# A change to a kernel

A Trainium2 kernel in raw Bass. Each change is traced through the code before it is run; then its result is given, and at the end why.

## The inputs

From the reference program:

~~~python
D_MODEL = 1024
BATCH = 1
SEQ = 512
DEPTH = 2
CHUNK = 64
GLA_HEADS = 4
GLA_DK = 64
GLA_DV = 128
GLA_GATE_RANK = 16
GLA_TAU = 16.0
SB_HEADS = 8
SB_DIM = 64
SB_BLOCK = 128
C_HEADS = 16
C_KV_HEADS = 4
C_DIM = 64
SWA_WINDOW = 128
N_WIN_CHUNKS = SWA_WINDOW // CHUNK
T5_BUCKETS = 32
T5_MAX_DIST = 128
D_FF = 2816
CONV_WIDTH = 3
EPS = 1e-6
AB_SPLITS = [GLA_HEADS * GLA_DK, GLA_HEADS * GLA_DK, GLA_HEADS * GLA_DV,
             GLA_HEADS * GLA_DV, GLA_GATE_RANK,
             SB_HEADS * SB_DIM, SB_HEADS * SB_DIM, SB_HEADS * SB_DIM]
AB_IN = sum(AB_SPLITS)
AB_OUT_IN = GLA_HEADS * GLA_DV + SB_HEADS * SB_DIM
C_SPLITS = [C_HEADS * C_DIM, C_KV_HEADS * C_DIM, C_KV_HEADS * C_DIM]
C_IN = sum(C_SPLITS)
kernel_name = "hybrid_gla_stickbreak_swa_convffn"
_drawn_inputs = setup_inputs
def setup_inputs(seed: int = 0) -> dict:
    key = jax.random.key(seed)
    ks = jax.random.split(key, 20)
    n_even = (DEPTH + 1) // 2
    n_odd = DEPTH // 2
    f32 = jnp.float32
    def w(k, shape, fan_in):
        return jax.random.normal(k, shape, f32) * fan_in ** -0.5
    def gain(k, shape):
        return 1.0 + 0.05 * jax.random.normal(k, shape, f32)
    return {
        "x": jax.random.normal(ks[0], (BATCH, SEQ, D_MODEL), f32),
        "norm_mix": gain(ks[1], (DEPTH, D_MODEL)),
        "norm_ffn": gain(ks[2], (DEPTH, D_MODEL)),
        "norm_final": gain(ks[3], (D_MODEL,)),
        "ab_w_in": w(ks[4], (n_even, D_MODEL, AB_IN), D_MODEL),
        "ab_w_gate2": w(ks[5], (n_even, GLA_GATE_RANK, GLA_HEADS * GLA_DK), GLA_GATE_RANK),
        "ab_b_gate": 0.1 * jax.random.normal(ks[6], (n_even, GLA_HEADS * GLA_DK), f32),
        "ab_gla_norm": gain(ks[7], (n_even, GLA_HEADS * GLA_DV)),
        "ab_w_out": w(ks[8], (n_even, AB_OUT_IN, D_MODEL), AB_OUT_IN),
        "c_w_qkv": w(ks[9], (n_odd, D_MODEL, C_IN), D_MODEL),
        "c_sinks": 0.5 * jax.random.normal(ks[10], (n_odd, C_HEADS), f32),
        "c_w_out": w(ks[11], (n_odd, C_HEADS * C_DIM, D_MODEL), C_HEADS * C_DIM),
        "rel_bias": 0.5 * jax.random.normal(ks[12], (T5_BUCKETS, C_HEADS), f32),
        "ffn_w_up": w(ks[13], (DEPTH, D_MODEL, 2 * D_FF), D_MODEL),
        "ffn_conv_w": w(ks[14], (DEPTH, CONV_WIDTH, 2 * D_FF), CONV_WIDTH),
        "ffn_conv_b": 0.01 * jax.random.normal(ks[15], (DEPTH, 2 * D_FF), f32),
        "ffn_w_down": w(ks[16], (DEPTH, D_FF, D_MODEL), D_FF),
    }
def setup_inputs(seed=0):
    import zlib
    import numpy as np
    out = dict(_drawn_inputs(seed))
    spreads = {}
    factors = {'ab_b_gate': 2.734, 'c_sinks': 8.0, 'ffn_conv_b': 5.589}
    for name, (base, spread) in spreads.items():
        noise = np.random.default_rng([zlib.crc32(name.encode()), seed]).standard_normal(out[name].shape)
        drawn = base * np.exp(spread * noise) if base else spread * noise
        out[name] = __import__('jax').numpy.asarray(drawn.astype(out[name].dtype))
    for name, factor in factors.items():
        out[name] = (out[name] * factor).astype(out[name].dtype)
    return out
~~~

## The kernel

This version passes the check below. Parts that the changes do not touch are left out, as marked.

~~~python
from contextlib import ExitStack
import numpy as np
import concourse.bass as bass
from concourse import mybir
F32 = mybir.dt.float32
F32R = mybir.dt.float32r
BF16 = mybir.dt.bfloat16
ACT = mybir.ActivationFunctionType
ALU = mybir.AluOpType
AX = mybir.AxisListType
P = 128
T = 512
D = 1024
KC = D // P
TT = T // P
LAYERS = 2
CHUNK = 64
NCH = T // CHUNK
# ... lines 19 to 22 left out
CH, CKV, CD = 16, 4, 64
# ... lines 24 to 27 left out
RAW = 4
SPL = 2
UC = KC * P
MIX0 = ([("qb", 0), ("kb", 0)] + [("vb", i) for i in range(4)]
        + [("qb", 1), ("kb", 1), ("kg", 0), ("kg", 1), ("kg", 2), ("qb", 2), ("kb", 2), ("qb", 3)]
# ... lines 33 to 39 stand in the diff
DN = (6, 6, 5, 5)
DOFF = (0, 6, 12, 17)
U_OUT0 = N0
U_UP0 = U_OUT0 + KC
U_DN0 = U_UP0 + UP
U_MIX1 = U_DN0 + 4 * KC
U_OUT1 = U_MIX1 + N1
U_UP1 = U_OUT1 + KC
U_DN1 = U_UP1 + UP
U_END = U_DN1 + 4 * KC
def parts_of(units):
    return [("unit", u, (q, q + 1)) for u in units for q in range(8)]
def joined(seq):
    out = []
    for step in seq:
        if out and step[0] == "unit" == out[-1][0] and step[1] == out[-1][1]:
            out[-1] = ("unit", step[1], (out[-1][2][0], step[2][1]))
        else:
            out.append(step)
    return out
# ... lines 60 to 66 left out
def mix0_order():
    def unit(name, i=0):
        return parts_of([MIX0.index((name, i))])
    def ev(name, i=0):
        return [(name, i, None)]
    def cut(name, i, *steps):
        parts, at = [], 0
        for q, step in zip(steps[::2], steps[1::2]):
            parts += unit(name, i)[at:q] + ev(step)
# ... lines 76 to 78 left out
    seq = q[:4] + k[:4] + ev("sq", 0) + q[4:] + ev("sq", 1) + k[4:]
    seq += unit("vb", 0) + ev("ssq") + cut("vb", 1, 6, "rinv")
    seq += cut("vb", 2, 4, "z", 6, "z_exp") + ev("z_ln") + cut("vb", 3, 4, "z_soft")
    fill = sum((parts_of([u]) for u in range(6, N0)), [])
    for at, name, i in reversed(GLA_AT):
        fill[at:at] = ev(name, i)
    def take(n):
        got = []
        while fill and (n or fill[0][0] != "unit"):
            n -= fill[0][0] == "unit"
            got.append(fill.pop(0))
        return got
    seq += take(SB_PARTS[0][0]) + ev("sfx")
    for h in range(1, SH):
        before, to_exp, to_ln, to_soft, to_sfx = SB_PARTS[h]
        pair_before = ev("pv", h // 2 - 1) if h % 2 == 0 else []
        seq += take(before) + ev("z", h) + pair_before + take(to_exp) + ev("z_exp", h) + take(to_ln) + ev("z_ln", h)
        seq += take(to_soft) + ev("z_soft", h) + take(to_sfx) + ev("sfx", h)
    seq += take(SB_PARTS[SH][0]) + ev("pv", SH // 2 - 1) + take(len(fill))
    seq = with_splits(seq)
    seq += [("out", 0, (4, 5, 6)), ("out", 1, (4, 5, 6)), ("out", 0, (7,)), ("out", 1, (7,)),
            ("out", 0, (0, 1, 2, 3)), ("out", 1, (0, 1, 2, 3))]
    return joined(seq)
def with_splits(seq):
    out = []
    for step in seq:
        out.append(step)
        if step[0] == "unit" and step[2][1] == 8:
            out.append(("split", step[1], None))
    return out
SW_SPLIT = (4, 4, 4, 4, 4, 4, 4, 4, 4)
SW_PARTS = ((2, 2, 1, 8), (0, 2, 1, 9), (0, 2, 1, 6), (0, 2, 1, 6), (0, 2, 1, 7), (0, 2, 1, 6), (4, 2))
def mix1_order():
    def ev(name, i=0):
        return [(name, i, None)]
    def whole(u):
        return parts_of([u]) + ev("split", u)
    seq = whole(0) + ev("ssq") + whole(1) + parts_of([2])[:3] + ev("rinv") + parts_of([2])[3:]
    fill = []
    for u in range(3, N1):
        fill += parts_of([u])[:SW_SPLIT[u - 3]] + ev("split", u - 1) + parts_of([u])[SW_SPLIT[u - 3]:]
    fill += ev("split", N1 - 1)
    def take(n):
        got = []
        while fill and (n or fill[0][0] != "unit"):
            n -= fill[0][0] == "unit"
            got.append(fill.pop(0))
        return got
    for n in range(6):
# ... lines 128 to 140 stand in the diff
S_SINK = S_CONV + LAYERS * UP * 4
S_END = S_SINK + CH // 2
ZOFF = (0, 512, 1024, 896)
ZW = (512, 384, 256, 128)
ZN = 1280
def trunk(nc, xT, w_mix0, w_mix1, w_up, w_down, small, wg2, bias, out):
    ctx = ExitStack()
    with ctx:
# ... lines 149 to 153 left out
        h_hi = sb("h_hi", [P, KC, T], F32R)
        h_lo = sb("h_lo", [P, KC, T], F32R)
        w_raw = [sb(f"w_raw{r}", [P, UC]) for r in range(RAW)]
        w_hi = [sb(f"w_hi{s}", [P, UC], F32R) for s in range(SPL)]
        w_lo = [sb(f"w_lo{s}", [P, UC], F32R) for s in range(SPL)]
# ... lines 159 to 197 left out
        dec = s0("dec", [P, GH // 2, NCH])
# ... lines 199 to 201 left out
        st = [b[:, 0:2, :].rearrange("p a t -> p (a t)").rearrange("p (c v) -> p c v", c=NCH)
# ... lines 203 to 206 left out
        def s1(name, shape, dt=F32):
            return sb(name, shape, dt, m1)
        q1 = s1("q1", [P, KC // 2, NCH, 2, CHUNK])
        k1 = s1("k1", [P, 2, CHUNK + T])
        v1 = s1("v1", [P, TT, CKV * CD])
        v1s = s1("v1s", [P, TT, CKV * CD])
# ... lines 213 to 219 stand in the diff
        ess = [s1(f"es{k}", [P, NCH]) for k in range(2)]
        den = s1("den", [P, NCH])
        rd = s1("rd", [P, NCH])
# ... lines 223 to 228 stand in the diff
        us = [sb(f"us{k}", [P, 2 + T]) for k in range(2)]
        cv = [sb(f"cv{k}", [P, T]) for k in range(4)]
        ps = ctx.enter_context(nc.psum_tensor("ps", [P, 8, T], F32))
        zs = ps[:, 4:7, :].rearrange("p b t -> p (b t)")
        B_O = 7
        B_RES = 4
# ... lines 235 to 238 left out
        B_SC, B_T, B_PV = 2, 4, 6
        w_loaded = [sem(f"w_loaded{r}") for r in range(RAW)]
        w_hi_ready = sem("w_hi_ready")
        w_lo_ready = sem("w_lo_ready")
        unit_done = sem("unit_done")
# ... lines 244 to 261 left out
        a_taken = sem("a_taken")
# ... lines 263 to 302 left out
        c_bias = sem("c_bias")
# ... lines 304 to 335 left out
        def a_before(units, u):
            return sum(n not in B_PARTS for n, _ in units[:u])
        def a_bank0(a):
            return B_Z + a if a < 2 else a % 2
# ... lines 340 to 345 stand in the diff
        def v_tile(tt, n_cols):
            return ps[:, B_PV + tt // 2, (tt % 2) * n_cols:(tt % 2 + 1) * n_cols]
        def b_before(units, u):
            return TT * sum(n in B_PARTS and i == B_PARTS[n] - 1 for n, i in units[:u])
        def b_order(a):
            return (a % 2, 1 - a % 2, 2, 3)
        A_MIX0, B_MIX0 = a_before(MIX0, N0), b_before(MIX0, N0)
# ... lines 353 to 373 left out
        def _(sp):
            def unit(u, r, src, cols=UC):
                sp.wait_ge(w_lo_ready, u - (RAW - 1))
                sp.dma_start(w_raw[r][:, 0:cols], src).then_inc(w_loaded[r], 16)
            def one(t, i):
                return t[bass.ds(i, 1)].rearrange("o p c -> (o p) c")
            for u in range(RAW):
                sp.dma_start(w_raw[u][:, :], w_mix0[u]).then_inc(w_loaded[u], 16)
# ... lines 382 to 385 left out
            with sp.Fori(1, U_UP0 // RAW) as i:
# ... lines 387 to 411 left out
        def _(pool):
# ... lines 413 to 422 left out
            step(g.affine_select(out=ident[:, :], in_=ident[:, :], compare_op=ALU.not_equal, fill=1.0,
# ... lines 424 to 426 left out
            step(g.affine_select(out=negmask[:, :], in_=negmask[:, :], compare_op=ALU.is_ge, fill=0.0,
                                 base=0, pattern=[[-1, P]], channel_multiplier=1))
            step(g.memset(tri_f[:, :], -1.0))
            step(g.affine_select(out=tri_f[:, :], in_=tri_f[:, :], compare_op=ALU.is_ge, fill=0.0,
                                 base=0, pattern=[[-1, P]], channel_multiplier=1))
            step(g.memset(tri16[:, :], 1.0 / TAU))
            step(g.affine_select(out=tri16[:, :], in_=tri16[:, :], compare_op=ALU.is_gt, fill=0.0,
# ... lines 434 to 442 left out
            for half in range(2):
                cols = slice(2 * half, 2 * half + 2)
                pool.wait_ge(var_ready, 2 * LAYERS + half + 1)
                g.tensor_tensor(rinv_col[:, cols], var_col[:, cols], mhalf[:, cols], ALU.pow).then_inc(rcol_ready, 1)
        @block.scalar
        def _(act):
            s = nc.scalar
            def hi(u, gen, r, cols=UC):
# ... lines 451 to 459 stand in the diff
                if not last:
                    s.activation(blk(h_hi, c), blk(x, c), ACT.Copy, scale=gain_at(norm, c)).then_inc(hi_ready, 1)
                s.activation(sq[:, :], blk(x, c), ACT.Square).then_inc(sq_ready, 1)
            def rinv_copy(norm):
                act.wait_ge(rbc_done, norm + 1)
                s.activation(rinv[:, :], ps[:, B_RINV, :], ACT.Copy).then_inc(rinv_ready, 1)
# ... lines 466 to 468 left out
            for c in range(KC):
                if c % 4 == 0:
                    act.wait_ge(w_loaded[c // 4], 16)
                    s.activation(w_hi[c // 4][:, :], w_raw[c // 4][:, :], ACT.Copy).then_inc(w_hi_ready, 1)
# ... lines 473 to 476 left out
                s.activation(h_hi[:, c, :], x[:, c, :], ACT.Copy, scale=gain_at(0, c)).then_inc(hi_ready, 1)
            def b_evac(dst, n_cols, src, tiles):
                for tt in tiles:
                    s.activation(dst[:, tt, :], src(tt, n_cols), ACT.Copy,
                                 scale=rinv_col[:, tt:tt + 1]).then_inc(b_taken, 1)
            for name, i, span in SEQ0:
                if name == "unit":
                    n, part = MIX0[i]
                    if n in B_PARTS and part == B_PARTS[n] - 1:
                        dst, order = {"vb": vb, "va": va, "kg": kg}[n], b_order(a_before(MIX0, i))
                        if span[0] < 4 <= span[1]:
                            act.wait_ge(b_half, b_before(MIX0, i + 1) // TT)
                            b_evac(dst, B_COLS[n], b_tile, order[0:2])
                        if span[1] == 8:
                            act.wait_ge(unit_done, i + 1)
                            b_evac(dst, B_COLS[n], b_tile, order[2:4])
                elif name == "split":
                    hi_static(i + SPL)
# ... lines 495 to 513 left out
                elif name == "pv":
                    act.wait_ge(sb_pv, i + 1)
                    s.activation(oc_hi[:, GH + i, :], ps[:, B_O, :], ACT.Copy).then_inc(oc_hi_ready, 1)
# ... lines 517 to 526 left out
                elif name == "gd":
                    act.wait_ge(g_total, 1)
                    s.activation(dec[:, :, :].rearrange("p a c -> p (a c)"), ps[:, B_G, 0:2 * NCH], ACT.Exp).then_inc(g_exp, 1)
                elif name == "go":
                    act.wait_ge(g_o, i + 1)
                    s.activation(oF[:, 2 * i:2 * i + 2, :].rearrange("p a t -> p (a t)"), g_banks, ACT.Copy).then_inc(g_ocopy, 1)
# ... lines 533 to 539 left out
                elif name == "silu":
                    act.wait_ge(a_taken, a_before(MIX0, MIX0.index(("ra", 2 * i + 1))) + 1)
                    s.activation(raT[:, 2 * i:2 * i + 2, :], raT[:, 2 * i:2 * i + 2, :], ACT.Silu).then_inc(silu_done, 1)
                elif name == "gout":
# ... lines 544 to 552 stand in the diff
                s.activation(gelu_warm[:, :], par[:, 0:1], ACT.Gelu_apprx_tanh).then_inc(warmed, 1)
                def up_hi(i, k, cols=UC):
                    hi(u_up + k + SPL + 4 * i, (u_up + k + SPL) // RAW + i, (u_up + k + SPL) % RAW, cols)
                def mid(i, k):
# ... lines 557 to 567 left out
                def y_hi_part(i, k):
                    act.wait_ge(y_mul, layer * FC + k // 2 + 2 * i + 1)
                    s.activation(blk(y_hi, k // 2 + 2 * i), cv[(k + 1) % 4][:, :], ACT.Copy).then_inc(yhi_ready, 1)
# ... lines 571 to 590 left out
                for k in range(4):
                    up_hi(UP // 4 - 1, k, UC if k < 4 - SPL else DN[k - 4 + SPL] * P)
                    mid(UP // 4 - 1, k)
                    later_stages(UP // 4 - 1, k)
                def down_hi(i, kk, cols):
                    hi(u_dn + kk + SPL + 8 * i, (u_dn + kk + SPL) // RAW + 2 * i, (u_dn + kk + SPL) % RAW, cols)
                for k in range(4, 4 + DRAIN):
                    if k == 3 + DRAIN:
                        down_hi(0, 0, DN[SPL] * P)
                    later_stages(UP // 4 - 1, k)
                def last_hi(k):
                    u = u_dn + 4 * (KC - 1) + k
                    act.wait_ge(w_loaded[u % RAW], 16 * (u // RAW) + 16)
                    act.wait_ge(unit_done, u_dn)
                    s.activation(last_w(h_hi, k), w_raw[u % RAW][:, 0:DN[k] * P], ACT.Copy).then_inc(w_hi_ready, 1)
                def last_squares():
                    for half in range(2):
                        act.wait_ge(x_updated, r0 + KC + half)
# ... lines 609 to 611 left out
                def down_pair(i, final):
                    for kk in range(1, 9):
                        if last and final and 4 <= kk + SPL < 8:
                            last_hi(kk + SPL - 4)
                        elif not final or kk + SPL < 8:
                            down_hi(i, kk, DN[(kk + SPL) % 4] * P)
                        elif next_cols is not None and kk < 8:
                            down_hi(i, kk, next_cols[kk + SPL - 8])
                        if last and final and kk == 7:
                            last_squares()
                        elif kk in (3, 7):
                            norm_tile(norm + 1, kk // 4 + 2 * i, r0 + kk // 4 + 2 * i, last)
# ... lines 624 to 634 stand in the diff
                    if MIX1[i] == ("v", 1):
                        act.wait_ge(unit_done, U_MIX1 + i + 1)
                        b_evac(v1, CKV * CD, v_tile, b_order(0))
                        act.wait_ge(b_taken, B_MIX0 + TT)
# ... lines 639 to 642 left out
                elif name == "s_exp":
# ... lines 644 to 652 left out
                    for c in range(NCH):
# ... lines 654 to 656 left out
                elif name == "t":
                    act.wait_ge(c_t, i + 1)
                    s.activation(prTs[i][:, :, :].rearrange("p c k -> p (c k)"),
                                 ps[:, B_T:B_T + 2, :].rearrange("p b t -> p (b t)"), ACT.Copy).then_inc(c_tc, 1)
# ... lines 661 to 667 stand in the diff
            v = nc.vector
            def lo(u, r, cols=UC):
# ... lines 670 to 677 stand in the diff
                v.tensor_tensor(ssq[:, :], ssq[:, :], squares, ALU.add).then_inc(ssq_added, 1)
            def h_lo_part(norm, c):
                dve.wait_ge(hi_ready, norm * KC + 1 + c)
                v.scalar_tensor_tensor(blk(h_lo, c), blk(x, c), gain_at(norm, c),
                                       blk(h_hi, c).bitcast(F32), ALU.mult, ALU.subtract).then_inc(lo_ready, 1)
            def res_add(c, bank, units):
                dve.wait_ge(unit_done, units)
                v.tensor_tensor(blk(x, c), ps[:, bank, :], blk(x, c), ALU.add).then_inc(x_updated, 1)
            def res_split(norm, c, r, last=False):
                if not last:
# ... lines 688 to 700 left out
            for c in range(KC):
                if c % 4 == 0:
                    lo_static(c // 4)
# ... lines 704 to 708 left out
            def a_evac0(u):
                (n, i), a = MIX0[u], a_before(MIX0, u)
                dve.wait_ge(unit_done, u + 1)
                src = ps[:, a_bank0(a), :]
# ... lines 713 to 718 left out
                ins.then_inc(a_taken, 1)
            for name, i, span in SEQ0:
# ... lines 721 to 734 left out
                elif name == "z_soft":
# ... lines 736 to 741 left out
                    v.tensor_tensor(sbL[:, :], sbS[:, :], sbH[:, :].bitcast(F32), ALU.subtract).then_inc(sb_lo, 1)
                elif name == "pv":
                    dve.wait_ge(oc_hi_ready, i + 1)
                    v.tensor_tensor(oc_lo[:, GH + i, :], ps[:, B_O, :],
                                    oc_hi[:, GH + i, :].bitcast(F32), ALU.subtract).then_inc(oc_lo_ready, 1)
# ... lines 747 to 749 left out
                elif name == "gz_v":
                    dve.wait_ge(g_ln, 1)
                    v.scalar_tensor_tensor(gL[:, :], g_banks, 0.0, gE[:, :], ALU.min, ALU.subtract).then_inc(g_log, 1)
# ... lines 753 to 756 left out
                elif name == "gkv_v":
                    dve.wait_ge(g_kv, i + 1)
                    dve.wait_ge(g_exp, 2)
                    for c in range(NCH):
# ... lines 761 to 763 left out
                        else:
                            dve.wait_ge(g_state, NCH * i + c)
# ... lines 766 to 775 left out
                elif name == "gout":
# ... lines 777 to 779 left out
                        v.scalar_tensor_tensor(oF[:, h, :], oF[:, h, :], par[:, S_GLA + h:S_GLA + h + 1],
                                               raT[:, h, :], ALU.mult, ALU.mult).then_inc(g_out, 1)
                    for h in (2 * i, 2 * i + 1):
# ... lines 783 to 792 stand in the diff
                    lo(u_up + k + SPL + 4 * i, (u_up + k + SPL) % RAW, cols)
                def up_scale(i, k):
                    dve.wait_ge(unit_done, u_up + k + 1 + 4 * i)
# ... lines 796 to 812 left out
                def y_lo_part(i, k):
                    dve.wait_ge(yhi_ready, layer * FC + k // 2 + 2 * i + 1)
                    p = k // 2 + 2 * i
                    v.tensor_tensor(blk(y_lo, p), cv[(k + 1) % 4][:, :], blk(y_hi, p).bitcast(F32),
                                    ALU.subtract).then_inc(ylo_ready, 1)
# ... lines 818 to 844 left out
                for k in range(4):
                    up_scale(UP // 4 - 1, k)
                    up_lo(UP // 4 - 1, k, UC if k < 4 - SPL else DN[k - 4 + SPL] * P)
                    later_stages(UP // 4 - 1, k)
                def down_lo(i, kk, cols):
                    lo(u_dn + kk + SPL + 8 * i, (u_dn + kk + SPL) % RAW, cols)
                for k in range(4, 4 + DRAIN):
                    if k == 3 + DRAIN:
                        down_lo(0, 0, DN[SPL] * P)
                    later_stages(UP // 4 - 1, k)
                def last_lo(k):
                    u = u_dn + 4 * (KC - 1) + k
                    dve.wait_ge(w_hi_ready, u + 1)
                    v.tensor_tensor(last_w(h_lo, k), w_raw[u % RAW][:, 0:DN[k] * P],
                                    last_w(h_hi, k).bitcast(F32), ALU.subtract).then_inc(w_lo_ready, 1)
                def down_pair(i, final):
                    for kk in range(1, 9):
                        j = kk // 4
                        tail = last and final and kk == 7
                        if kk in (3, 7) and not tail:
                            res_add(j + 2 * i, B_RES + j, u_dn + kk + 1 + 8 * i)
                        if last and final and 4 <= kk + SPL < 8:
                            last_lo(kk + SPL - 4)
                        elif not final or kk + SPL < 8:
                            down_lo(i, kk, DN[(kk + SPL) % 4] * P)
                        elif next_cols is not None and kk < 8:
                            down_lo(i, kk, next_cols[kk + SPL - 8])
                        if kk in (3, 7) and not tail:
                            res_split(norm + 1, j + 2 * i, r0 + j + 2 * i, last)
# ... lines 874 to 881 stand in the diff
                src, scale = ps[:, a_bank1(a_before(MIX1, i)), :], rinv[:, :]
                if n == "k":
                    ins = v.tensor_tensor(k1[:, part, CHUNK:CHUNK + T], src, scale, ALU.mult)
# ... lines 885 to 888 left out
                ins.then_inc(a_taken, 1)
            for name, i, span in SEQ1:
                if name == "unit" and span[1] == 8:
# ... lines 892 to 898 stand in the diff
                    v.memset(v1s[0:CHUNK, 0, :], 0.0).then_inc(c_pad, 1)
                    v.tensor_scalar(negsink[:, :], par[:, S_SINK:S_SINK + CH // 2], -1.0, None,
                                    ALU.mult).then_inc(c_sink, 1)
# ... lines 902 to 905 left out
                elif name == "s":
# ... lines 907 to 913 left out
                    v.tensor_tensor(sc[:, :, :].rearrange("p (h c) k -> p h c k", h=2),
                                    ps[:, B_SC:B_SC + 2, :].rearrange("p b (c k) -> p b c k", k=P),
                                    bias_sb[:, 2 * g:2 * g + 2, :].unsqueeze(2).broadcast_to([P, 2, NCH // 2, P]),
                                    ALU.add).then_inc(c_bias, 1)
                    dve.wait_ge(c_bias, i + 1)
# ... lines 919 to 925 left out
                    v.scalar_tensor_tensor(by_head(nm[:, :]), by_head(mx[:, :]), -1.0,
                                           negsink[:, 2 * g:2 * g + 2].unsqueeze(2).broadcast_to([P, 2, NCH // 2]),
                                           ALU.mult, ALU.min).then_inc(c_nm, 1)
                elif name == "s_norm":
# ... lines 930 to 935 left out
                    v.tensor_tensor(pr[:, :, :], pr[:, :, :], rd[:, :].unsqueeze(2).broadcast_to([P, NCH, P]),
                                    ALU.mult).then_inc(c_p, 1)
                elif name == "o":
                    g, b = i // 2, i % 2
# ... lines 940 to 946 stand in the diff
                for c in range(c0, c1):
                    v.scalar_tensor_tensor(x[:, c, tok_half(half)], x[:, c, tok_half(half)], gain_at(2 * LAYERS, c),
                                           ps[:, B_RBC[half], 0:TH], ALU.mult, ALU.mult).then_inc(out_ready, 1)
            for half in range(2):
                toks, cols = tok_half(half), slice(2 * half, 2 * half + 2)
# ... lines 952 to 960 left out
                v.tensor_scalar(var_col[:, cols], ps[:, B_SSQ, cols], 1.0 / D, EPS, ALU.mult, ALU.add).then_inc(var_ready, 1)
# ... lines 962 to 964 left out
                v.tensor_tensor(diag[:, toks].rearrange("p (a t) -> p a t", a=2),
                                ident[:, :].unsqueeze(1).broadcast_to([P, 2, P]),
                                rinv_col[:, cols].unsqueeze(2).broadcast_to([P, 2, P]), ALU.mult).then_inc(diag_ready, 1)
                last_scale(half, 0, KC if half else EARLY)
        @block.tensor
        def _(pe):
            mm = nc.tensor.matmul
            def three(dst, w, m, first, last, shared=False):
# ... lines 973 to 987 stand in the diff
            def b_unit(u, part, parts, tile, n_cols, span=(0, 8), a_taken_by=None):
                low_first = tile is b_tile and part == parts - 1
                if span[0] == 0:
                    pe.wait_ge(w_lo_ready, u + 1)
                blocks = -(-KC // parts)
                steps = (min(KC, (part + 1) * blocks) - part * blocks) * TT
                for step in range(span[0] * steps // 8, span[1] * steps // 8):
                    half, rest = divmod(step, steps // 2)
                    k, tt = rest // 2, (1 if low_first else 3) - 2 * (half - 2 * low_first * half) - rest % 2
                    c = part * blocks + k
# ... lines 998 to 1004 stand in the diff
                if span[1] == 8:
                    ins.then_inc(unit_done, 1)
            def ssq_mm(norm):
# ... lines 1008 to 1010 left out
                for tt in range(TT):
                    ins = mm(ps[:, B_SSQ, tt:tt + 1], ssq[:, tt * P:(tt + 1) * P], ones[:, 0:1],
# ... lines 1013 to 1016 left out
                mm(ps[:, B_RINV, :], ones[:, :], diag[:, :], start=True, stop=True).then_inc(rbc_done, 1)
            def out_blocks(units, u0, c, blocks, first, last, o_hi, o_lo, ready):
                if first:
# ... lines 1020 to 1032 stand in the diff
                return all(step[:2] != seq[at][:2] for step in seq[:at])
            def is_last(seq, at):
                return all(step[:2] != seq[at][:2] for step in seq[at + 1:])
# ... lines 1036 to 1048 stand in the diff
                def down_pair(i, first):
                    for j in range(2):
                        if not (first and r0 == 0):
                            pe.wait_ge(x_updated, r0 + j - 1 + 2 * i)
                        for k in range(4):
                            kk = u_dn + 4 * j + k
                            pe.wait_ge(w_lo_ready, kk + 1 + 8 * i)
                            if first and j == 0:
# ... lines 1057 to 1063 stand in the diff
                with pe.Fori(1, KC // 2 - (1 if last else 0)) as i:
                    down_pair(i, False)
                if last:
                    down_tail(u_dn, r0)
            def down_tail(u_dn, r0):
                pe.wait_ge(x_updated, r0 + KC - 3)
                for k in range(4):
                    u = u_dn + 4 * (KC - 2) + k
# ... lines 1072 to 1078 stand in the diff
                for half in range(2):
                    toks = tok_half(half)
                    for k in range(4):
                        if half == 0:
                            pe.wait_ge(w_lo_ready, u_dn + 4 * (KC - 1) + k + 1)
                        for b in range(DN[k]):
# ... lines 1085 to 1089 left out
                            w = tuple(last_w(t, k)[:, b * P:(b + 1) * P] for t in (h_hi, h_lo))
                            ins = three(ps[:, B_LAST[half], 0:TH], w, (y_hi[:, c, toks], y_lo[:, c, toks]),
# ... lines 1092 to 1095 left out
            def last_sum(half):
                pe.wait_ge(ssq_added, NADD * 2 * LAYERS + KC + half + 1)
                for tt in (2 * half, 2 * half + 1):
                    ins = mm(ps[:, B_SSQ, tt:tt + 1], ssq[:, tt * P:(tt + 1) * P], ones[:, 0:1], start=True, stop=True)
# ... lines 1100 to 1107 left out
            for at, (name, i, span) in enumerate(SEQ0):
                if name == "unit":
                    n, part = MIX0[i]
                    a, b_done = a_before(MIX0, i), b_before(MIX0, i)
                    if n in B_PARTS:
                        if part == 0 and span[0] == 0:
# ... lines 1114 to 1117 left out
                        b_unit(i, part, B_PARTS[n], b_tile, B_COLS[n], span,
                               a if a > 2 else None)
                    else:
                        if a >= 4 and span[0] == 0:
                            pe.wait_ge(a_taken, a - 1)
# ... lines 1123 to 1129 stand in the diff
                    rinv_mm(0)
                elif name == "z":
                    j, rows = i // 2, slice(SD * (i % 2), SD * (i % 2) + SD)
                    pe.wait_ge(a_taken, a_before(MIX0, MIX0.index(("kb", j))) + 1)
# ... lines 1134 to 1142 left out
                elif name == "sfx":
                    pe.wait_ge(sb_lo, i + 1)
                    for b in range(TT):
                        for c in range(b, TT):
                            lhs = negtri if c == b else negones
                            dst = zs[:, ZOFF[b] + (c - b) * P:ZOFF[b] + ZW[b]]
                            for part in (sbH, sbL):
                                ins = mm(dst, lhs[:, :], part[:, ZOFF[c]:ZOFF[c] + ZW[c]],
                                         start=False, stop=c == TT - 1 and part is sbL, skip_group_check=True)
# ... lines 1152 to 1161 left out
                elif name == "gt":
                    pe.wait_ge(b_taken, b_before(MIX0, MIX0.index(("kg", 2)) + 1))
                    for tt in range(TT):
                        ins = nc.tensor.transpose(ps[0:RANK, B_G, tt * P:(tt + 1) * P], kg[:, tt, GH * GK:KG],
# ... lines 1166 to 1188 left out
                elif name == "gkv":
                    pe.wait_ge(g_kd, 1)
                    pe.wait_ge(b_taken, B_MIX0)
                    if i:
                        pe.wait_ge(g_state, NCH * i)
                    for h in (2 * i, 2 * i + 1):
                        for c in range(NCH):
                            tok = slice(CHUNK * (c % 2), CHUNK * (c % 2) + CHUNK)
                            ins = mm(ps[GK * (h % 2):GK * (h % 2) + GK, B_G + c % 2, (c // 2) * GV:(c // 2 + 1) * GV],
                                     kg[tok, c // 2, h * GK:(h + 1) * GK], va[tok, c // 2, h * GV:(h + 1) * GV],
                                     start=True, stop=True)
                    ins.then_inc(g_kv, 1)
                elif name == "go":
                    pe.wait_ge(a_taken, a_before(MIX0, MIX0.index(("qa", 1))) + 1)
                    pe.wait_ge(g_state, 2 * NCH)
                    if i:
                        pe.wait_ge(g_ocopy, i)
                    for c in range(NCH):
# ... lines 1207 to 1219 left out
                elif name == "out":
                    if is_first(SEQ0, at):
                        pe.wait_ge(a_taken, A_MIX0 - 1 + i)
                    def ready(k):
                        pe.wait_ge(*((gla_lo_ready, k + 1) if k < GH else (oc_lo_ready, k - GH + 1)))
                    out_blocks(MIX0, U_OUT0, i, span, is_first(SEQ0, at), is_last(SEQ0, at), oc_hi, oc_lo, ready)
            out_tiles(MIX0, U_OUT0, 0, oc_hi, oc_lo)
            ffn(0, 1, U_UP0, U_DN0, KC, False)
            for at, (name, i, span) in enumerate(SEQ1):
                if name == "unit":
                    n, part = MIX1[i]
                    a = a_before(MIX1, i)
                    if n == "v":
                        b_unit(U_MIX1 + i, part, B_PARTS[n], v_tile, CKV * CD, span)
# ... lines 1234 to 1240 stand in the diff
                    rinv_mm(2)
                elif name == "s":
                    g, half = i // 2, i % 2
                    for unit in (("k", g // 2), ("q", 2 * g + 1)):
                        pe.wait_ge(a_taken, A_MIX0 + a_before(MIX1, MIX1.index(unit)) + 1)
                    pe.wait_ge(c_pad, 1)
                    pe.wait_ge(c_bias, i)
                    for c in range(4 * half, 4 * half + 4):
                        for hh in range(2):
                            rows = slice(CD * hh, CD * hh + CD)
                            ins = mm(ps[:, B_SC + hh, (c % 4) * P:(c % 4 + 1) * P],
# ... lines 1252 to 1254 left out
                elif name == "t":
                    if i == 0:
                        pe.wait_ge(a_taken, A_MIX0 + 4)
                    pe.wait_ge(c_p, i + 1)
                    pe.wait_ge(c_tc, i)
                    for c in range(NCH):
# ... lines 1261 to 1263 left out
                elif name == "o":
# ... lines 1265 to 1272 left out
                    for c in range(4 * half, 4 * half + 4):
                        vals = v1 if c % 2 else v1s
                        for hh in range(2):
                            kv = 2 * (g // 2) + hh
                            ins = mm(ps[CD * hh:CD * hh + CD, B_PV + half, (c % 4) * P:(c % 4 + 1) * P],
                                     vals[:, c // 2, kv * CD:(kv + 1) * CD], prTs[i][:, 4 * hh + c % 4, :],
                                     start=True, stop=True)
# ... lines 1280 to 1286 stand in the diff
            out_tiles(MIX1, U_OUT1, 2 * KC, o1_hi, o1_lo)
            ffn(1, 3, U_UP1, U_DN1, 3 * KC, True)
def t5_bucket(rel):
    buckets, far = 32, 128
# ... lines 1291 to 1298 left out
def moving(w):
    k, n = w.shape
    per = UC // n
    parts = -(-k // (P * per))
    w = np.concatenate([w, np.zeros((parts * per * P - k, n), w.dtype)])
    units = w.reshape(parts, per, P, n).transpose(0, 2, 1, 3).reshape(parts, P, per * n)
    return np.concatenate([units, np.zeros((parts, P, UC - per * n), w.dtype)], axis=2)
# ... lines 1306 to 1308 left out
def kernel(x, norm_mix, norm_ffn, norm_final, ab_w_in, ab_w_gate2, ab_b_gate, ab_gla_norm, ab_w_out,
# ... lines 1310 to 1321 left out
    w_mix0 = np.concatenate([np.stack([parts[n][i] for n, i in MIX0]), stationary(w_out0[0])])
    q_heads = [h for a in range(4) for h in (a, 4 + a)] + [h for a in range(4) for h in (8 + a, 12 + a)]
    wq, wk, wv = np.split(w_qkv[0], [CH * CD, CH * CD + CKV * CD], axis=1)
    wq = wq.reshape(D, CH, CD)[:, q_heads].reshape(D, CH * CD)
    parts = {"q": stationary(wq), "k": stationary(wk), "v": moving(wv)}
    wo = w_out1[0].reshape(CH, CD, D)[q_heads].reshape(CH * CD, D)
# ... lines 1328 to 1355 left out
~~~

## The check

Each version is built for the chip and then run in the instruction-level simulator with its race detector on. The run must end, and the outputs must be finite and agree with the reference within bounds. A version can fail by a data race, a semaphore race, a deadlock, NaN or inf, wrong values, a read of memory that it has not written, or a refusal by the build. The simulator fills memory that was never written with NaN and refuses most reads of bytes that still belong to an earlier tile.

## Change 1, to the kernel above

~~~diff
--- before.py
+++ after.py
@@ -33,7 +33,7 @@
         + [("va", i) for i in range(4)] + [("kb", 3), ("qa", 0), ("qa", 1)] + [("ra", i) for i in range(4)])
 KG = GH * GK + RANK
 N0 = len(MIX0)
-MIX1 = [("k", 0), ("q", 0), ("q", 1), ("k", 1)] + [("q", i) for i in range(2, 7)] + [("v", 0), ("v", 1), ("q", 7)]
+MIX1 = [("k", 0), ("q", 0), ("q", 1), ("k", 1)] + [("q", i) for i in range(2, 6)] + [("v", 0), ("v", 1), ("q", 6), ("q", 7)]
 N1 = len(MIX1)
 UP = 2 * FC
 DRAIN = 3
@@ -128,13 +128,19 @@
         before, to_t, to_exp, to_norm = SW_PARTS[n]
         seq += take(before) + ev("s", n) + take(to_t) + (ev("t", n - 1) if n else []) + take(to_exp) + ev("s_exp", n)
         seq += take(to_norm) + ev("s_norm", n)
-    seq += take(SW_PARTS[6][0]) + ev("t", 5) + take(SW_PARTS[6][1]) + ev("o", 0) + ev("o", 1) + take(len(fill))
-    seq += ev("o", 2) + ev("s", 6) + ev("o", 3) + ev("s_exp", 6) + ev("s", 7)
-    seq += [("out", 0, (0, 1)), ("out", 1, (0, 1))] + ev("s_norm", 6) + ev("o", 4) + ev("o", 5) + ev("s_exp", 7)
-    seq += [("out", 0, (2, 3))] + ev("t", 6) + [("out", 0, (4, 5))] + ev("s_norm", 7) + ev("o", 6) + ev("t", 7)
-    seq += [("out", 1, (2, 3))] + ev("o", 7) + [("out", 1, (4, 5))]
-    return joined(seq + [("out", 0, (6, 7)), ("out", 1, (6, 7))])
+    seq += take(SW_PARTS[6][0]) + ev("t", 5) + ev("o", 0) + take(SW_PARTS[6][1]) + ev("o", 1) + ev("o", 2)
+    seq += take(len(fill)) + ev("o", 3) + ev("s", 6) + ev("o", 4) + ev("o", 5) + ev("s", 7) + ev("s_exp", 6)
+    seq += [("out", 0, (0, 1, 2, 3, 4, 5))] + ev("s_norm", 6) + ev("s_exp", 7) + [("out", 1, (0, 1, 2, 3))]
+    seq += ev("t", 6) + [("out", 1, (4, 5))] + ev("s_norm", 7) + ev("o", 6) + [("out", 2, (0, 1))]
+    seq += ev("t", 7) + [("out", 2, (2, 3))] + ev("o", 7) + [("out", 2, (4, 5))]
+    return joined(seq + [("out", 0, (6, 7)), ("out", 1, (6, 7)), ("out", 2, (6, 7))])
 SEQ0, SEQ1 = mix0_order(), mix1_order()
+SPL1 = 3
+def slot(u):
+    return (U_MIX1 % 2, (U_MIX1 + 1) % 2, 2)[(u - U_MIX1) % 3] if U_MIX1 <= u < U_UP1 else u % SPL
+def slot_free(u):
+    last = [k for k in range(u) if slot(k) == slot(u)]
+    return max(last[-1] + 1 if last else 0, U_UP0 if slot(u) >= SPL else 0)
 S_GAIN = 0
 S_GLA = S_GAIN + 5 * KC
 S_CONV = S_GLA + GH
@@ -213,7 +219,8 @@
         bias_sb = s1("bias_sb", [P, CH // 2, P])
         scs = [s1(f"sc{k}", [P, NCH, P]) for k in range(2)]
         prs = [s1(f"pr{k}", [P, NCH, P]) for k in range(2)]
-        prTs = [s1(f"prT{n}", [P, NCH, P]) for n in range(CH // 2)]
+        prTs = [s1(f"prT{n}", [P, NCH, P]) for n in range(CH // 2 - 2)]
+        prTs += prTs[0:2]
         mx = s1("mx", [P, NCH])
         nms = [s1(f"nm{k}", [P, NCH]) for k in range(2)]
         rss = [s1(f"rs{k}", [P, NCH]) for k in range(2)]
@@ -223,6 +230,8 @@
         negsink = s1("negsink", [P, CH // 2])
         o1_hi = s1("o1_hi", [P, KC, T], F32R)
         o1_lo = s1("o1_lo", [P, KC, T], F32R)
+        w_hi.append(s1("w_hi2", [P, UC], F32R))
+        w_lo.append(s1("w_lo2", [P, UC], F32R))
         m1.close()
         y_hi = sb("y_hi", [P, FC, T], F32R)
         y_lo = sb("y_lo", [P, FC, T], F32R)
@@ -340,6 +349,8 @@
         def a_bank1(a):
             return a % 2 + (B_T if a in (2, 3) else 0)
         def out_bank(c, units):
+            if units is MIX1 and c in (2, 3):
+                return B_SC + c - 2
             return (a_before(units, len(units)) + c) % 2 if c < 2 else B_RES + c % 2
         def b_tile(tt, n_cols):
             return ps[:, tt, 0:n_cols]
@@ -451,9 +462,11 @@
                 act.wait_ge(w_loaded[r], 16 * gen + 16)
                 act.wait_ge(unit_done, u - (SPL - 1))
                 s.activation(w_hi[r % SPL][:, 0:cols], w_raw[r][:, 0:cols], ACT.Copy).then_inc(w_hi_ready, 1)
-            def hi_static(u, cols=UC):
-                if u < U_END:
-                    hi(u, u // RAW, u % RAW, cols)
+            def hi_static(u):
+                r, n = u % RAW, slot(u)
+                act.wait_ge(w_loaded[r], 16 * (u // RAW) + 16)
+                act.wait_ge(unit_done, slot_free(u))
+                s.activation(w_hi[n][:, :], w_raw[r][:, :], ACT.Copy).then_inc(w_hi_ready, 1)
             def norm_tile(norm, c, r, last=False):
                 act.wait_ge(x_updated, r + 1)
                 act.wait_ge(ssq_added, norm * NADD + 1 + c)
@@ -544,9 +557,10 @@
                     for h in (2 * i, 2 * i + 1):
                         act.wait_ge(g_out, h + 1)
                         s.activation(oc_hi[:, h, :], oF[:, h, :], ACT.Copy).then_inc(gla_hi_ready, 1)
-            def w_out(norm, u0, r0):
+            def w_out(norm, u0, r0, ahead):
                 for c in range(KC):
-                    hi_static(u0 + c + SPL)
+                    if c + ahead < KC + SPL:
+                        hi_static(u0 + c + ahead)
                     norm_tile(norm, c, r0 + c)
             def ffn(layer, norm, u_up, u_dn, r0, next_cols, last):
                 act.wait_ge(warmed, layer)
@@ -624,11 +638,12 @@
                 with act.Fori(0, KC // 2 - 1) as i:
                     down_pair(i, False)
                 down_pair(KC // 2 - 1, True)
-            w_out(1, U_OUT0, 0)
+            w_out(1, U_OUT0, 0, SPL)
             ffn(0, 1, U_UP0, U_DN0, KC, [UC] * SPL, False)
+            hi_static(U_MIX1 + SPL)
             for name, i, span in SEQ1:
                 if name == "split":
-                    hi_static(U_MIX1 + i + SPL)
+                    hi_static(U_MIX1 + i + SPL1)
                 elif name == "unit" and span[1] == 8:
                     if i == 0:
                         act.dma_start(bias_sb[:, :, :], bias.rearrange("p (n k) -> p n k", k=P)).then_inc(bias_loaded, 16)
@@ -661,7 +676,7 @@
                 elif name == "o":
                     act.wait_ge(c_pv, i + 1)
                     s.activation(o1_half(o1_hi, i // 2, i % 2), o1_psum(i % 2), ACT.Copy).then_inc(o1_hi_ready, 1)
-            w_out(3, U_OUT1, 2 * KC)
+            w_out(3, U_OUT1, 2 * KC, SPL1)
             ffn(1, 3, U_UP1, U_DN1, 3 * KC, None, True)
         @block.vector
         def _(dve):
@@ -670,8 +685,10 @@
                 dve.wait_ge(w_hi_ready, u + 1)
                 v.tensor_tensor(w_lo[r % SPL][:, 0:cols], w_raw[r][:, 0:cols],
                                 w_hi[r % SPL][:, 0:cols].bitcast(F32), ALU.subtract).then_inc(w_lo_ready, 1)
-            def lo_static(u, cols=UC):
-                lo(u, u % RAW, cols)
+            def lo_static(u):
+                dve.wait_ge(w_hi_ready, u + 1)
+                v.tensor_tensor(w_lo[slot(u)][:, :], w_raw[u % RAW][:, :], w_hi[slot(u)][:, :].bitcast(F32),
+                                ALU.subtract).then_inc(w_lo_ready, 1)
             def add_sq(norm, c, squares=sq[:, :]):
                 dve.wait_ge(sq_ready, norm * KC + 1 + c)
                 dve.wait_ge(ssq_added, norm * NADD + 1 + c)
@@ -783,10 +800,11 @@
                         dve.wait_ge(gla_hi_ready, h + 1)
                         v.tensor_tensor(oc_lo[:, h, :], oF[:, h, :], oc_hi[:, h, :].bitcast(F32),
                                         ALU.subtract).then_inc(gla_lo_ready, 1)
-            def w_out(norm, u0, r0, units):
+            def w_out(norm, u0, r0, units, ahead):
                 for c in range(KC):
                     res_add(c, out_bank(c, units), u0 + c + 1)
-                    lo_static(u0 + c + SPL)
+                    if c + ahead < KC + SPL:
+                        lo_static(u0 + c + ahead)
                     res_split(norm, c, r0 + c)
             def ffn(layer, norm, u_up, u_dn, r0, next_cols, last):
                 def up_lo(i, k, cols=UC):
@@ -874,8 +892,9 @@
                 with dve.Fori(0, KC // 2 - 1) as i:
                     down_pair(i, False)
                 down_pair(KC // 2 - 1, True)
-            w_out(1, U_OUT0, 0, MIX0)
+            w_out(1, U_OUT0, 0, MIX0, SPL)
             ffn(0, 1, U_UP0, U_DN0, KC, [UC] * SPL, False)
+            lo_static(U_MIX1 + SPL)
             def a_evac1(i):
                 n, part = MIX1[i]
                 dve.wait_ge(unit_done, U_MIX1 + i + 1)
@@ -892,7 +911,7 @@
                     if i >= 2 and MIX1[i][0] not in B_PARTS:
                         a_evac1(i)
                 elif name == "split":
-                    lo_static(U_MIX1 + i + SPL)
+                    lo_static(U_MIX1 + i + SPL1)
                 elif name == "ssq":
                     rms(2)
                     v.memset(k1[:, :, 0:CHUNK], 0.0).then_inc(c_pad, 1)
@@ -940,7 +959,7 @@
                     dve.wait_ge(o1_hi_ready, i + 1)
                     v.tensor_tensor(o1_half(o1_lo, g, b), o1_psum(b), o1_half(o1_hi, g, b).bitcast(F32),
                                     ALU.subtract).then_inc(o1_lo_ready, 1)
-            w_out(3, U_OUT1, 2 * KC, MIX1)
+            w_out(3, U_OUT1, 2 * KC, MIX1, SPL1)
             ffn(1, 3, U_UP1, U_DN1, 3 * KC, None, True)
             def last_scale(half, c0, c1):
                 dve.wait_ge(rbc_done, 2 * LAYERS + half + 1)
@@ -973,15 +992,15 @@
                 mm(dst, w[0], m[0], start=first, stop=False, skip_group_check=shared)
                 mm(dst, w[0], m[1], start=False, stop=False, skip_group_check=shared)
                 return mm(dst, w[1], m[0], start=False, stop=last, skip_group_check=shared)
-            def w_blocks(r, c, n=P):
-                return tuple(t[r % SPL][:, c * n:(c + 1) * n] for t in (w_hi, w_lo))
-            def a_unit(u, r, bank, h_blocks=None, span=(0, KC)):
+            def w_blocks(s, c, n=P):
+                return tuple(t[s][:, c * n:(c + 1) * n] for t in (w_hi, w_lo))
+            def a_unit(u, s, bank, h_blocks=None, span=(0, KC)):
                 if span[0] == 0:
                     pe.wait_ge(w_lo_ready, u + 1)
                 for c in range(*span):
                     if h_blocks is not None:
                         pe.wait_ge(lo_ready, h_blocks + c + 1)
-                    ins = three(ps[:, bank, :], w_blocks(r, c), (h_hi[:, c, :], h_lo[:, c, :]),
+                    ins = three(ps[:, bank, :], w_blocks(s, c), (h_hi[:, c, :], h_lo[:, c, :]),
                                 c == 0, c == KC - 1)
                 if span[1] == KC:
                     ins.then_inc(unit_done, 1)
@@ -998,7 +1017,7 @@
                     if a_taken_by is not None and c == 0 and tt == 1:
                         pe.wait_ge(a_taken, a_taken_by)
                     tok = slice(tt * P, (tt + 1) * P)
-                    ins = three(tile(tt, n_cols), (h_hi[:, c, tok], h_lo[:, c, tok]), w_blocks(u % RAW, k, n_cols),
+                    ins = three(tile(tt, n_cols), (h_hi[:, c, tok], h_lo[:, c, tok]), w_blocks(slot(u), k, n_cols),
                                 c == 0 and (tile is b_tile or tt % 2 == 1), c == KC - 1, tile is v_tile)
                     if low_first and step == steps // 2 - 1:
                         ins.then_inc(b_half, 1)
@@ -1020,13 +1039,13 @@
                     pe.wait_ge(w_lo_ready, u0 + c + 1)
                 for k in blocks:
                     ready(k)
-                    ins = three(ps[:, out_bank(c, units), :], w_blocks((u0 + c) % RAW, k),
+                    ins = three(ps[:, out_bank(c, units), :], w_blocks(slot(u0 + c), k),
                                 (o_hi[:, k, :], o_lo[:, k, :]), first and k == blocks[0], last and k == blocks[-1])
                 if last:
                     ins.then_inc(unit_done, 1)
             def out_tiles(units, u0, r0, o_hi, o_lo):
-                for c in range(2, KC):
-                    if c >= 4:
+                for c in range(3 if units is MIX1 else 2, KC):
+                    if c >= (6 if units is MIX1 else 4):
                         pe.wait_ge(x_updated, r0 + c - 1)
                     out_blocks(units, u0, c, range(KC), True, True, o_hi, o_lo, lambda k: None)
             def is_first(seq, at):
@@ -1036,13 +1055,13 @@
             def ffn(layer, norm, u_up, u_dn, r0, last):
                 def up(i, k):
                     pe.wait_ge(u_scaled, layer * UP + k - 3 + 4 * i)
-                    a_unit(u_up + k + 4 * i, u_up + k, k)
-                a_unit(u_up, u_up, 0, norm * KC)
+                    a_unit(u_up + k + 4 * i, (u_up + k) % SPL, k)
+                a_unit(u_up, slot(u_up), 0, norm * KC)
                 ssq_mm(norm)
-                a_unit(u_up + 1, u_up + 1, 1)
+                a_unit(u_up + 1, slot(u_up + 1), 1)
                 rinv_mm(norm)
-                a_unit(u_up + 2, u_up + 2, 2)
-                a_unit(u_up + 3, u_up + 3, 3)
+                a_unit(u_up + 2, slot(u_up + 2), 2)
+                a_unit(u_up + 3, slot(u_up + 3), 3)
                 with pe.Fori(1, UP // 4) as i:
                     for k in range(4):
                         up(i, k)
@@ -1057,7 +1076,7 @@
                                 pe.wait_ge(ylo_ready, layer * FC + DOFF[k] + DN[k])
                             for b in range(DN[k]):
                                 c = DOFF[k] + b
-                                ins = three(ps[:, B_RES + j, :], w_blocks(kk, b),
+                                ins = three(ps[:, B_RES + j, :], w_blocks(kk % SPL, b),
                                             (y_hi[:, c, :], y_lo[:, c, :]), c == 0, c == FC - 1)
                             ins.then_inc(unit_done, 1)
                 down_pair(0, True)
@@ -1072,7 +1091,7 @@
                     pe.wait_ge(w_lo_ready, u + 1)
                     for b in range(DN[k]):
                         c = DOFF[k] + b
-                        ins = three(ps[:, B_RES, :], w_blocks(u % RAW, b), (y_hi[:, c, :], y_lo[:, c, :]),
+                        ins = three(ps[:, B_RES, :], w_blocks(slot(u), b), (y_hi[:, c, :], y_lo[:, c, :]),
                                     c == 0, c == FC - 1)
                     ins.then_inc(unit_done, 1)
                 pe.wait_ge(u_scaled, LAYERS * UP)
@@ -1123,7 +1142,7 @@
                         if b_done and span[0] == 0:
                             after_group = MIX0[i - 1][0] in B_PARTS
                             pe.wait_ge(b_taken, b_done - TT + 1 if after_group else b_done)
-                        a_unit(i, i, a_bank0(a), 0 if i < 2 else None, span)
+                        a_unit(i, slot(i), a_bank0(a), 0 if i < 2 else None, span)
                 elif name == "ssq":
                     ssq_mm(0)
                 elif name == "rinv":
@@ -1234,7 +1253,7 @@
                     else:
                         if a >= 4 and span[0] == 0:
                             pe.wait_ge(a_taken, A_MIX0 + a - 1)
-                        a_unit(U_MIX1 + i, U_MIX1 + i, a_bank1(a), 2 * KC if i == 0 else None, span)
+                        a_unit(U_MIX1 + i, slot(U_MIX1 + i), a_bank1(a), 2 * KC if i == 0 else None, span)
                 elif name == "ssq":
                     ssq_mm(2)
                 elif name == "rinv":
@@ -1280,7 +1299,10 @@
                     ins.then_inc(c_pv, 1)
                 elif name == "out":
                     if is_first(SEQ1, at):
-                        pe.wait_ge(a_taken, A_MIX0 + a_before(MIX1, N1) - 1 + i)
+                        if i < 2:
+                            pe.wait_ge(a_taken, A_MIX0 + a_before(MIX1, N1) - 1 + i)
+                        else:
+                            pe.wait_ge(c_bias, CH // 2)
                     def ready(k):
                         pe.wait_ge(o1_lo_ready, 2 * (k // 2) + 2)
                     out_blocks(MIX1, U_OUT1, i, span, is_first(SEQ1, at), is_last(SEQ1, at), o1_hi, o1_lo, ready)
~~~

### Trace

1. Hunks in order.
- `MIX1`: v0, v1 move to places 8, 9 and q6 to 10.
- `mix1_order`: `o` steps move earlier, `s` 7 precedes `s_exp` 6, out tile 2 joins the interleave. New `SPL1`, `slot`, `slot_free`.
- `prTs`: six buffers, 6 and 7 alias 0 and 1. New `w_hi2`, `w_lo2` in the `m1` region.
- `out_bank`: MIX1 tiles 2, 3 go to banks 2, 3.
- ACT `hi_static`, DVE `lo_static`: use `slot`. `w_out` gains `ahead`; one extra split of unit `U_MIX1 + SPL`; split steps look 3 ahead.
- PE: `w_blocks` takes a slot; callers pass `slot(u)` or `% SPL`. `out_tiles` starts at 3 for MIX1 and waits from c = 6. Out tile 2 waits on `c_bias`.

2. Constants. MIX0 has 2+4+8+4+3+4 = 25 units, so U_OUT0 = 25 and U_UP0 = 33. The code's 22 `y` blocks (6+6+5+5) give UP = 44, U_DN0 = 77, U_MIX1 = 109. N1 = 12: U_OUT1 = 121, U_UP1 = 129, U_DN1 = 173.
Slots: 109→1, 110→0, 111→2, 112→1, ..., 121→1, 122→0, 123→2, 124→1, 125→0, 126→2, 127→1, 128→0, 129→1, 130→0, 131→1.

3. Is each unit split exactly once and in order? MIX0 splits give 2..26, and `w_out(1, ..., SPL)` gives 27..34 (c + 2 < 10 always). FFN 0 goes on to 110 through `next_cols`, into `r % SPL` = 1 for 109 and 0 for 110, equal to `slot`. Then 111, then `i + SPL1` for i = 0..11 gives 112..123. `w_out(3)` gives 124..130 (c = 0..6), and `up_hi(0,0)` starts at 131. There is no gap, so `w_lo_ready, u + 1` keeps its meaning.

4. Is a slot overwritten early? `slot_free(112)` = 110, as 109 held slot 1. `slot_free(123)` = 121, 124 gives 122, 129 gives 128 (127 held slot 1), 130 gives 129. Unit 131 uses `hi` with wait 130, and slot 1 was held by 129. Unit 132 waits 131, slot 0 held by 130. In MIX0 `slot_free(u)` = u - 1, the old value. No early write appears.

5. First write of slot 2: `slot_free(111)` has no predecessor and returns only 33, while the `m1` bytes overlap `y_hi`, `y_lo` of layer 0. Could PE still be reading them? ACT reaches `hi_static(U_MIX1 + SPL)` after the final `norm_tile(norm + 1, 7, ...)`, which waits `x_updated` for the eighth tile. That increment is DVE's `res_add`, behind `unit_done` = u_dn + 32 = 109. All down matmuls have therefore completed. DVE's `lo_static(111)` follows the same `res_add`. If the bytes lie beyond `y` over MIX0 buffers, unit 33 and more are done. In layer 1, `y` and conv buffers are written after up units complete, behind unit 126 on PE. Safe in both directions.

6. Space: two `[P, 1024]` fp32 add 8192 bytes per partition; two `prT` of 8·128·4 = 4096 leave. The `m1` sum is unchanged.

7. `prTs` alias. Copy `t` 6 writes `prTs[0]`, read by PE `o` 0. ACT waits `c_t, 7`, and PE issues t 6 after o 0..5. The Trainium skill's TensorE page says matmuls start and complete in program order, so o 0 has finished. t 7 writes `prTs[1]`, read by o 1, also earlier. o 6 and o 7 read their own data from the aliases; o 6 precedes t 7, and the buffers differ.

8. Fill positions. Units 3..11 give 72 parts. SW_PARTS rows sum to 13, 12, 9, 9, 10, 9 = 62. s 2 starts at 25 and q3 (place 5) ends at 24. s 4 starts at 43 and q5 (place 7) ends at 40. v1 ends at 56; o 0 comes at 66. q7 ends at 72 and s 6 comes after. `split` 10 falls at 68, waiting `unit_done` 120, q6, which ended at 64. Nothing needed stands later in the sequence.
The evacuation of v and the v1s transfer occur at v1's end, before o 0 on ACT. PE's waits in `o` are left out.

9. A-bank reuse: q6 is a = 8, q7 is a = 9, as v is not counted. The wait `A_MIX0 + a - 1` covers a - 2. Out 0 (bank 0) waits A_MIX0 + 9, so a = 8 is taken; out 1 waits for a = 9.

10. s 7 before s_exp 6. PE's s 7 waits `c_bias, 7`, given by DVE's s 6. DVE's s 7 writes the odd `sc`, `nm`; s_exp 6 reads the even ones. The odd reader, exp 5, came before: t 5 already needed `c_p` 6. The inner DVE waits are left out; even a wait for exp 6 would be met, because ACT's exp 6 depends on s 6 and o 5, not s 7.

11. Out tiles 2, 3 in banks 2, 3. The last reader of the scores there is DVE's s 7, whose bank read increments `c_bias` to 8. PE waits `c_bias, CH // 2` = 8 before out 2; tile 3 follows on PE. FFN's first use of banks 2, 3 comes after `a_unit(u_up, ..., norm * KC)` has waited `lo_ready` for eight tiles, behind every `res_add`. That closes both ends.

12. Tiles 4..7 use banks 4, 5, 4, 5. Tile 6 waits x_updated 21 = 16 + 5, so tile 4 was read; tile 7 waits 22, tile 5 read. Tile 4 follows t 7's copy out of bank 4, on which o 7's operand depends; that wait stands in omitted lines.

13. Out block data. `ready(5)` needs `o1_lo_ready` 6, and o 5 precedes. Blocks 6, 7 need 8, after o 7. Out 1 and out 2 run 0..7 in order, with one first and one last step each; completions come 0, 1, 2, so `unit_done` goes 122, 123, 124. Units 121, 122, 123 sit in three distinct slots while open.

14. Deadlock in `w_out(3)`? ACT at c = 5 waits 128, that is tile 6; PE's tile 6 needs `res_add(4)` and w_lo 128, split at c = 3. ACT at c = 6 waits 129, tile 7; this needs `res_add(5)`, which DVE runs before `lo_static(129)`, and w_lo 129, split at c = 4. DVE waits only for hi 129, already issued at ACT c = 5. It proceeds.

15. Other `w_blocks` callers. `up` uses `(u_up + k) % SPL` and 4i is even. `down_pair` uses `kk % SPL` with 8i even; `down_tail` uses slot = u % 2. v units use `slot(117)`, `slot(118)`, matching the writer. Operand types are unchanged F32R.

16. Weighing: no fault was found. The riskiest access is the first write to `w_hi2` in the `m1` region, with an explicit wait of 33; `act.wait_ge(x_updated, r + 1)` in the final `norm_tile` also stands before it. The remaining risk lies in omitted waits in `o` and `s`. The forecast is a pass.

Verdict before the run: it passes the check (chance of passing: 85 in 100).

### Result

The version passed the check. It also gave the right result on a Trainium2 chip.

## Why change 1 passed

A near version read memory that it had not written, or went out of bounds:

~~~text
RuntimeError: Attempt to read data for sbuf tensor w_hi2 (id: 81) accessed memory that's potentially conflicting with
  - oc_lo (line 156, 
~~~

From that version to this one:

~~~diff
--- before.py
+++ after.py
@@ -138,5 +138,5 @@
 SPL1 = 3
 def slot(u):
-    return ((U_MIX1 + 1) % 2, U_MIX1 % 2, 2)[(u - U_MIX1 - 1) % 3] if U_MIX1 <= u < U_UP1 else u % SPL
+    return (U_MIX1 % 2, (U_MIX1 + 1) % 2, 2)[(u - U_MIX1) % 3] if U_MIX1 <= u < U_UP1 else u % SPL
 def slot_free(u):
     last = [k for k in range(u) if slot(k) == slot(u)]
~~~

The change makes two address rules meet at the first two layer 1 units. With `U_MIX1` = 109, units 109 and 110 are still split inside `ffn(0, ..., [UC] * SPL, False)`. That path writes `w_hi[r % SPL]`, so slot 1 for 109 and slot 0 for 110. PE reads them through `a_unit(U_MIX1 + i, slot(U_MIX1 + i), ...)`.

The line `return (U_MIX1 % 2, (U_MIX1 + 1) % 2, 2)[(u - U_MIX1) % 3]` gives 1 and 0, so reader and writer agree. Slot 2 is first named for 111, which the added `hi_static(U_MIX1 + SPL)` and `lo_static(U_MIX1 + SPL)` fill.

The near version indexed with `(u - U_MIX1 - 1) % 3`. For 109 that is (-1) % 3 = 2, so the reader's slot is 2 while the data went to slot 1. Nothing had written `w_hi2` by then, and its bytes, in the `m1` region, overlap those of `oc_lo`, as the message reports. The message names exactly that read and that older tensor; that unit 109's matmul is the reader is likely, since the message does not name the instruction.

The deciding rule, that reader and writer must name the same slot, comes from the code. The refusal of the stale bytes comes from the message.

The trace in hindsight. The forecast was right. Step 3 decided it: "into `r % SPL` = 1 for 109 and 0 for 110, equal to `slot`", which is the equality that the near version breaks. Step 15 confirmed the other callers.

Step 16 ranked the first write to `w_hi2` as riskiest; the near run failed instead on a read of `w_hi2`, which step 3 had closed. Steps 8, 10 and 12 rested partly on left-out waits in `o` and `s`; the passing run found no failure there in the simulator, and the chip result was right.

To carry over. When a rotation of buffers grows from two to three part way through a kernel, compute the slot for the first units that the old rotation's loop still fills, and check that reader and writer name the same buffer.
